# A change to a kernel

A Trainium2 kernel in Tile. Each change is traced through the code before it is run; then its result is given, and at the end why.

## The inputs

From the reference program:

~~~python
D_MODEL = 1024
BATCH = 1
SEQ = 512
DEPTH = 1
DN_HEADS = 8
DN_HEAD_DIM = 128
DN_DIM = DN_HEADS * DN_HEAD_DIM
DN_CHUNK = 64
CONV_WIDTH = 4
SGU_GROUPS = 8
SGU_GROUP_DIM = 128
SGU_DIM = SGU_GROUPS * SGU_GROUP_DIM
SGU_CHUNK = 128
N_GROUPS = 4
EXPERTS_PER_GROUP = 4
N_EXPERTS = N_GROUPS * EXPERTS_PER_GROUP
TOP_K_IN_GROUP = 2
EXPERT_FF = 256
DEEPNORM_ALPHA = (2.0 * DEPTH) ** 0.25
DEEPNORM_BETA = (8.0 * DEPTH) ** -0.25
LN_EPS = 1e-5
NORM_EPS = 1e-6
PROJ_SIZES = (3 * DN_DIM, DN_DIM, DN_HEADS, DN_HEADS, 2 * SGU_DIM, D_MODEL, D_MODEL)
PROJ_DIM = sum(PROJ_SIZES)
kernel_name = "hybrid_deltanet_sgu_hmoe_deepnorm"
_drawn_inputs = setup_inputs
def setup_inputs(seed: int = 0) -> dict:
    key = jax.random.key(seed)
    ks = jax.random.split(key, 24)
    f32 = jnp.float32
    nrm = lambda k, shape, scale: jax.random.normal(k, shape, f32) * scale
    dt = jnp.exp(jax.random.uniform(ks[4], (DEPTH, DN_HEADS), f32,
                                    minval=float(np.log(1e-3)), maxval=float(np.log(1e-1))))
    return {
        "x": nrm(ks[0], (BATCH, SEQ, D_MODEL), 1.0),
        "w_in": nrm(ks[1], (DEPTH, D_MODEL, PROJ_DIM), D_MODEL ** -0.5),
        "conv_w": nrm(ks[2], (DEPTH, CONV_WIDTH, 3 * DN_DIM), CONV_WIDTH ** -0.5),
        "a_log": jnp.log(jax.random.uniform(ks[3], (DEPTH, DN_HEADS), f32, minval=1.0, maxval=16.0)),
        "dt_bias": dt + jnp.log(-jnp.expm1(-dt)),
        "dn_norm_g": 1.0 + nrm(ks[5], (DEPTH, DN_HEAD_DIM), 0.1),
        "w_dn_out": nrm(ks[6], (DEPTH, DN_DIM, D_MODEL), DN_DIM ** -0.5),
        "sgu_ln_g": 1.0 + nrm(ks[7], (DEPTH, SGU_DIM), 0.1),
        "sgu_ln_b": nrm(ks[8], (DEPTH, SGU_DIM), 0.02),
        "spatial_w": nrm(ks[9], (DEPTH, SGU_GROUPS, SGU_CHUNK, SGU_CHUNK), 0.05),
        "spatial_b": 1.0 + nrm(ks[10], (DEPTH, SGU_GROUPS, SGU_CHUNK), 0.1),
        "w_sgu_out": nrm(ks[11], (DEPTH, SGU_DIM, D_MODEL), SGU_DIM ** -0.5),
        "w_out": nrm(ks[12], (DEPTH, D_MODEL, D_MODEL), D_MODEL ** -0.5 * DEEPNORM_BETA),
        "ln1_g": 1.0 + nrm(ks[13], (DEPTH, D_MODEL), 0.1),
        "ln1_b": nrm(ks[14], (DEPTH, D_MODEL), 0.02),
        "router_group_w": nrm(ks[15], (DEPTH, D_MODEL, N_GROUPS), D_MODEL ** -0.5),
        "router_group_b": nrm(ks[16], (DEPTH, N_GROUPS), 0.01),
        "router_expert_w": nrm(ks[17], (DEPTH, D_MODEL, N_EXPERTS), D_MODEL ** -0.5),
        "router_expert_b": nrm(ks[18], (DEPTH, N_EXPERTS), 0.01),
        "expert_w_gate": nrm(ks[19], (DEPTH, N_EXPERTS, D_MODEL, EXPERT_FF), D_MODEL ** -0.5),
        "expert_w_up": nrm(ks[20], (DEPTH, N_EXPERTS, D_MODEL, EXPERT_FF), D_MODEL ** -0.5),
        "expert_w_down": nrm(ks[21], (DEPTH, N_EXPERTS, EXPERT_FF, D_MODEL), EXPERT_FF ** -0.5 * DEEPNORM_BETA),
        "ln2_g": 1.0 + nrm(ks[22], (DEPTH, D_MODEL), 0.1),
        "ln2_b": nrm(ks[23], (DEPTH, D_MODEL), 0.02),
    }
def setup_inputs(seed=0):
    import zlib
    import numpy as np
    out = dict(_drawn_inputs(seed))
    spreads = {}
    factors = {'dn_norm_g': 2.798,
     'sgu_ln_g': 5.025,
     'sgu_ln_b': 45.889,
     'spatial_b': 2.847,
     'router_group_b': 26.886,
     'router_expert_b': 29.559,
     'ln2_b': 2.925}
    for name, (base, spread) in spreads.items():
        noise = np.random.default_rng([zlib.crc32(name.encode()), seed]).standard_normal(out[name].shape)
        drawn = base * np.exp(spread * noise) if base else spread * noise
        out[name] = __import__('jax').numpy.asarray(drawn.astype(out[name].dtype))
    for name, factor in factors.items():
        out[name] = (out[name] * factor).astype(out[name].dtype)
    return out
~~~

## The kernel

This version passes the check below. Parts that the changes do not touch are left out, as marked.

~~~python
import math
from collections import deque
from contextlib import ExitStack
import numpy as np
import concourse.bass as bass
import concourse.tile as tile
from concourse import mybir
from concourse._compat import with_exitstack
F32 = mybir.dt.float32
F32R = mybir.dt.float32r
F16 = mybir.dt.float16
BF16 = mybir.dt.bfloat16
I32 = mybir.dt.int32
AF = mybir.ActivationFunctionType
ALU = mybir.AluOpType
AX = mybir.AxisListType
D = 1024
S = 512
NT = 4
H = 8
KT = 8
NE = 16
FF = 256
ALPHA = 2.0 ** 0.25
LN_EPS = 1e-5
NORM_EPS = 1e-6
NEG = -1e30
CAP = 128
NBLK = S // CAP
COLS = {"q": 0, "k": 1024, "v": 2048, "z": 3072, "ab": 4096, "u": 4112, "vs": 5136, "gdn": 6160, "gsgu": 7184}
@with_exitstack
def body(ctx: ExitStack, tc: tile.TileContext, P: dict, out):
    nc = tc.nc
    V, A, G, T, SP = nc.vector, nc.scalar, nc.gpsimd, nc.tensor, nc.sync
    psA = ctx.enter_context(tc.tile_pool(name="psA", bufs=4, space=bass.MemoryType.PSUM))
    psB = ctx.enter_context(tc.tile_pool(name="psB", bufs=4, space=bass.MemoryType.PSUM))
    dram = ctx.enter_context(tc.tile_pool(name="dram", bufs=1, space=bass.MemoryType.DRAM))
    AKB = 196
    CKB = 11.75
    n_all = int((AKB + CKB) * 256)
    first = nc.sbuf_base
    slab = nc.alloc_sbuf_tensor("slab", [128, n_all], F32)
    base = -(-first // 32) * 32
    uid = [0]
    def place(off, n, dt, parts=128):
        uid[0] += 1
        return nc.alloc_sbuf_tensor_at(f"r{uid[0]}", [parts, n], dt, offset=base + off * 4).ap()
    def shaped(ap, shape):
        names = "abcd"[:len(shape)]
        if len(shape) == 1:
            return ap
        return ap.rearrange(f"p ({' '.join(names)}) -> p {' '.join(names)}", **{n: v for n, v in zip(names[1:], shape[1:])})
    def reg(kb, *shape, dt=F32):
        n = int(np.prod(shape))
        o = int(round(kb * 256))
        assert o + n <= n_all, (kb, shape)
        return shaped(place(o, n, dt), shape)
    def regr(kb, *shape):
        return reg(kb, *shape, dt=F32R)
    def both(kb, *shape):
        return reg(kb, *shape), regr(kb, *shape)
    f_ = lambda ap: ap.bitcast(F32)
    def pa():
        t = psA.tile([128, 512], F32, name="pa")
        return t
    def pb():
        t = psB.tile([128, 512], F32, name="pb")
        return t
    def v3(ap, b=128):
        return ap.rearrange("p (a b) -> p a b", b=b)
    coff = [AKB * 256]
    def carve(off, shape, dt, parts=128):
        half = dt in (F16, BF16)
        n = int(np.prod(shape))
        w = (n + 1) // 2 if half else n
        assert off + w <= n_all, (off, shape)
        return shaped(place(off, n, dt, parts), shape), off + -(-w // 8) * 8
    def cst(*shape, dt=F32, parts=128):
        ap, coff[0] = carve(coff[0], shape, dt, parts)
        return ap
    def temps(kb, limit_kb):
        o = [int(kb * 256)]
        def get(*shape, dt=F32, parts=128):
            ap, o[0] = carve(o[0], shape, dt, parts)
            assert o[0] <= limit_kb * 256, (kb, o)
            return ap
        return get
# ... lines 88 to 91 left out
    V.tensor_scalar(ident, jp, 0.0, None, op0=ALU.is_equal)
    def bcast(src_ap, n):
        return bass.AP(tensor=src_ap.tensor, offset=src_ap.offset, ap=[[0, 128], [1, n]])
    def brow(al, src_ap, n):
        t = al(n)
        SP.dma_start(t, bcast(src_ap, n))
        return t
    XR = reg(104, NT, D)
    XHI = regr(0, KT, S)
    XLO = regr(16, KT, S)
    x_in = P["x"][0].rearrange("(i p) d -> p i d", p=128)
    def xload(n):
        SP.dma_start(XR[:, :, n * 256:n * 256 + 256], x_in[:, :, n * 256:n * 256 + 256])
    xload(0)
    w_in = P["w_in"][0]
    K = tc.keep_in_program_order
    WRAW = [32, 40, 48]
    WHI = [56, 64]
    wcnt = [0]
    def split(raw, lo, hi, eng=V, pin=lambda ins: ins):
        pin(A.activation(hi, raw, AF.Copy))
        pin(eng.tensor_tensor(lo, raw, f_(hi), ALU.subtract))
# ... lines 114 to 128 left out
        def __init__(self, aps):
            self.aps, self.kn = aps, aps[0].shape[1]
        def __getitem__(self, ix):
            p, k, c = ix
            return self.aps[k // self.kn][p, k % self.kn, c]
    def wload(src, fetched=None, pin=lambda ins: ins):
        parts, i = fetched or wfetch(src)
        kn, n = parts[0][0].shape[1:]
        his = [regr(WHI[i % 2] + m * 8 / len(parts), kn, n) for m in range(len(parts))]
        for (raw, lo), hi in zip(parts, his):
            split(raw, lo, hi, V, pin)
        return Pieces(his), Pieces([lo for _, lo in parts])
    def wcol(name, cch):
        return w_in[:, COLS[name] + cch * 256:COLS[name] + (cch + 1) * 256]
    def whalf(src, cg, kh):
        return src[kh * 512:kh * 512 + 512, cg * 512:cg * 512 + 512]
# ... lines 145 to 164 left out
    V.tensor_scalar(upper, jp, 0.0, None, op0=ALU.is_ge)
    ones = cst(128)
    V.memset(ones, 1.0)
    def warm(n):
        p = pb()
        for _ in range(n):
            K(T.matmul(p[:, 0:128], ones, ones, start=True, stop=True))
    def xturn(k):
        p = pb()
        for i in range(NT):
            K(T.transpose(p[:, i * 128:(i + 1) * 128], XR[:, i, k * 128:(k + 1) * 128], ident))
        K(A.activation(XHI[:, k, :], p, AF.Copy))
        K(V.tensor_tensor(XLO[:, k, :], p, f_(XHI[:, k, :]), ALU.subtract))
    def mm3(o, lh, ll, rh, rl, first, last, pin=lambda ins: ins):
        pin(T.matmul(o, lh, rh, start=first, stop=False))
        pin(T.matmul(o, lh, rl, start=False, stop=False))
        pin(T.matmul(o, ll, rh, start=False, stop=last))
    def chan_tile(w, j, rh=None, rl=None, pin=lambda ins: ins):
        whi, wlo = w
        p = pa()
        for k in range(KT):
            mm3(p, whi[:, k, j * 128:(j + 1) * 128], wlo[:, k, j * 128:(j + 1) * 128],
                XHI[:, k, :] if rh is None else rh(k), XLO[:, k, :] if rl is None else rl(k),
                k == 0, k == KT - 1, pin)
        return p
    def tok_half(p, w, i, kh, lh=None, ll=None, cs=slice(0, 512), pin=lambda ins: ins, ks=range(4)):
        whi, wlo = w
        ts = slice(i * 128, (i + 1) * 128)
        for k in ks:
            mm3(p, (XHI if lh is None else lh)[:, kh * 4 + k, ts], (XLO if ll is None else ll)[:, kh * 4 + k, ts],
                whi[:, k, cs], wlo[:, k, cs], kh + k == 0, kh == 1 and k == 3, pin)
    def tok_group(src, cg, use):
        ps = []
        for kh in range(2):
            w = wload(whalf(src, cg, kh))
            for i in range(NT):
                if kh == 0:
                    ps.append(pa())
                tok_half(ps[i], w, i, kh)
                if kh == 1:
                    use(i, ps[i])
    Z = reg(168, NT, D)
    def z_use(cg, pin=lambda ins: ins):
        return lambda i, p: pin(A.activation(Z[:, i, cg * 512:(cg + 1) * 512], p, AF.Silu))
    warm(8)
    pz = [pa() for _ in range(NT)]
    def z_first(w, kh, m):
        for i in range(NT):
            tok_half(pz[i], w, i, kh, pin=K, ks=range(2 * m, 2 * m + 2))
# ... lines 214 to 228 left out
    HC = (H, NT)
# ... lines 230 to 244 left out
    B8 = lambda ap: ap[:, :, None].to_broadcast([128, H, NT])
    magic = cst(1, dt=I32)
    G.iota(magic, pattern=[[0, 1]], base=0x5f3759df, channel_multiplier=0)
    early = [coff[0]]
# ... lines 249 to 252 left out
    A.activation(se, se, AF.Exp, scale=-1.0)
    A.activation(beta, pab[:, 8:16], AF.Exp, scale=-1.0)
    V.tensor_scalar(su, se, 1.0, None, op0=ALU.add)
    A.activation(sl, su, AF.Ln)
    V.tensor_scalar(su, su, 1.0, None, op0=ALU.subtract)
    V.tensor_tensor(su, se, su, ALU.subtract)
    V.tensor_tensor(sl, sl, su, ALU.add)
    V.scalar_tensor_tensor(sl, sx, 0.0, sl, op0=ALU.max, op1=ALU.add)
# ... lines 261 to 263 left out
    V.tensor_scalar(beta, beta, 1.0, None, op0=ALU.add)
# ... lines 265 to 281 left out
    V.tensor_scalar(nG, Gc, -1.0, None, op0=ALU.mult)
    V.tensor_tensor(kd, gl, gc, ALU.subtract)
    A.activation(kd, kd, AF.Exp)
    p = pb()
# ... lines 286 to 288 left out
    gcd = dram.tile([32, 128], F32, name="gcd")
    SP.dma_start(gcd, gcT)
    QK = reg(136, NT, H, 128)
    DM = QK
    KTr = reg(72, H, S)
    QTr = reg(88, H, S)
    VT = reg(104, NT, H, 128)
    AT = reg(120, NT, H, 128)
    XM = reg(152, NT, H, 128)
    YM = AT
    CONV = [192, 194]
    ccnt = [0]
    def scratch(*shape):
        ccnt[0] += 1
        return reg(CONV[ccnt[0] % 2], *shape)
    def conv_silu(p, n, dst):
        acc = scratch(S)
        wc = lambda j: colT[:, j * 24 + n:j * 24 + n + 1]
        A.activation(acc, p, AF.Copy, scale=wc(3))
        for s in (1, 2, 3):
            V.scalar_tensor_tensor(acc[:, s:], p[:, :S - s], wc(3 - s), acc[:, s:], op0=ALU.mult, op1=ALU.add)
        return A.activation(dst, acc, AF.Silu)
# ... lines 311 to 316 left out
    def a_matrix(h):
        p = pkk[h]
        for c in range(NT):
            V.scalar_tensor_tensor(AT[:, c, h], p[:, c * 128:(c + 1) * 128], fk[:, h, c:c + 1], DM[:, c, h],
                                   op0=ALU.mult, op1=ALU.mult)
    for c in range(NT):
        src = bass.AP(tensor=gcd.tensor, offset=gcd.offset + c * 128, ap=[[0, 128], [NT * 128, H], [1, 128]])
        SP.dma_start(DM[:, c], src)
    for h in range(H):
# ... lines 326 to 339 left out
        if h == 1:
            for c in range(NT):
                with tc.issue_after(silu.ins):
                    G.affine_select(out=DM[:, c], in_=DM[:, c], compare_op=ALU.is_ge, fill=NEG, base=0,
                                    pattern=[[0, 8], [1, 128]], channel_multiplier=-1)
# ... lines 345 to 351 left out
    PRD = reg(160, 256)
    XD = reg(184, 32, 32)
    XDT = reg(188, 32, 32)
    dA = dram.tile([4, 32, 32, 32], F32, name="dA")
    dX = dram.tile([4, 32, 32, 32], F32, name="dX")
    dY = dram.tile([4, 32, 32, 32], F32, name="dY")
# ... lines 358 to 369 left out
    for t in range(31):
        n, m = 31 - t, t + 1
        prd = PRD[:, :n * m].rearrange("p (a b) -> p a b", b=m)
        V.tensor_tensor(prd, XD[:, t:t + 1, :m].to_broadcast([128, n, m]),
                        ADt[:, t, m:, None].to_broadcast([128, n, m]), ALU.mult)
        V.tensor_tensor(XD[:, m:, :m], XD[:, m:, :m], prd, ALU.subtract)
    V.tensor_copy(XDT, XD.rearrange("p t s -> p s t"))
    for c in range(2, NT):
# ... lines 378 to 388 left out
    V.tensor_scalar(rs, rs, 0.5, None, op0=ALU.mult)
# ... lines 390 to 410 left out
    def block_q(c, hs):
# ... lines 412 to 423 left out
        else:
            A.activation(xm[:, :, 0:96], v3(p[:, 0:384], 96), AF.Copy)
    def block_level(n, c, hs):
        qm, ym = XM[:, c, hs, 0:n], YM[:, c, hs, 128 - n:128]
        p = pb()
        for u in range(4):
            T.matmul(p[:n, u * n:(u + 1) * n], qm[:, u], ym[:, u], start=True, stop=True)
        pv = v3(p[:n, 0:4 * n], n)
        if n == 96:
            V.tensor_tensor(ym[:n], ym[:n], pv, ALU.subtract)
        elif hs.start:
            A.activation(ym[:n], pv, AF.Copy, scale=-1.0)
        else:
            V.tensor_scalar(ym[:n], pv, -1.0, None, op0=ALU.mult)
    fv = deque([wfetch(wcol("v", 0)), wfetch(wcol("v", 1))])
    for cch in range(4):
        w = wload(None, fv.popleft())
        if cch < 2:
            fv.append(wfetch(wcol("v", cch + 2)))
        for j in range(2):
            h = cch * 2 + j
# ... lines 445 to 462 left out
    SS = reg(184, H, 128)
    QS = reg(188, H, 128)
    KD = reg(192, H, 128)
    B128 = lambda ap: ap[:, :, None].to_broadcast([128, 4, 128])
    for c in range(NT):
# ... lines 468 to 475 left out
        for hh in range(2):
            hs = slice(hh * 4, hh * 4 + 4)
            if c > 0:
# ... lines 479 to 488 left out
                for u in range(4):
                    h = hh * 4 + u
                    A.activation(QS[:, h], p[:, u * 128:(u + 1) * 128], AF.Copy, scale=Gc[:, h, c:c + 1])
            p = pb()
            for u in range(4):
# ... lines 494 to 511 left out
            else:
                A.activation(QK[:, c, hs], v3(p), AF.Copy)
    UG = [both(152 + 2 * gi, S) for gi in range(8)]
    for cch in range(4):
# ... lines 516 to 519 left out
    def rsqrt(y, t, a):
        n = t.shape[1]
        yi, ti = y.bitcast(I32), t.bitcast(I32)
        V.tensor_scalar(yi, ti, 1, None, op0=ALU.logical_shift_right)
        V.tensor_tensor(yi, magic.to_broadcast([128, n]), yi, ALU.subtract)
        for _ in range(3):
            V.tensor_tensor(a, y, y, ALU.mult)
            V.scalar_tensor_tensor(a, a, -0.5, t, op0=ALU.mult, op1=ALU.mult)
            V.scalar_tensor_tensor(y, a, 1.5, y, op0=ALU.add, op1=ALU.mult)
    OHI = regr(72, NT, H, 128)
    OLO = regr(88, NT, H, 128)
    ms, ory, ort = cst(NT, H), cst(NT, H), cst(NT, H)
    early.append(coff[0])
    for c in range(NT):
        for h in range(H):
# ... lines 535 to 540 left out
        for hh in range(2):
            hs = slice(hh * 4, hh * 4 + 4)
            p = pb()
            for u in range(4):
                T.transpose(p[:, u * 128:(u + 1) * 128], QK[:, c, hh * 4 + u], ident)
            A.activation(OHI[:, c, hs], v3(p), AF.Copy, scale=ngc_)
            V.scalar_tensor_tensor(OLO[:, c, hs], v3(p), ngc_, f_(OHI[:, c, hs]), op0=ALU.mult, op1=ALU.subtract)
    VS = reg(104, NT, D)
    for cg in range(2):
        tok_group(w_in[:, COLS["vs"]:COLS["vs"] + D], cg,
                  lambda i, p: A.activation(VS[:, i, cg * 512:(cg + 1) * 512], p, AF.Gelu))
    WSR = reg(120, 8, 128)
    WST = reg(124, 8, 128)
    EG = reg(128, 8, 128)
# ... lines 555 to 557 left out
    for hh in range(2):
        p = pb()
        for u in range(4):
            T.transpose(p[:, u * 128:(u + 1) * 128], WSR[:, hh * 4 + u], ident)
        A.activation(WST[:, hh * 4:hh * 4 + 4], v3(p), AF.Copy)
    SP.dma_start(EG.rearrange("p a b -> p (a b)"), bcast(P["spatial_b"][0], 1024))
    for hh in range(2):
# ... lines 565 to 572 left out
    def ln_part(ap, i, n, parts):
        w = D // parts
        V.bn_stats(st[:, i, n], ap[:, n * w:(n + 1) * w])
    def rstd_steps(c):
        yi = rst.bitcast(I32)
        V.tensor_scalar(yi[:, c], lnt.bitcast(I32)[:, c], 1, None, op0=ALU.logical_shift_right)
        V.tensor_tensor(yi[:, c], magic, yi[:, c], ALU.subtract)
        V.tensor_scalar(lnt[:, c], lnt[:, c], -0.5, None, op0=ALU.mult)
        for _ in range(3):
            V.tensor_scalar(lna[:, c], rst[:, c], rst[:, c], lnt[:, c], op0=ALU.mult, op1=ALU.mult)
            V.tensor_scalar(rst[:, c], lna[:, c], 1.5, rst[:, c], op0=ALU.add, op1=ALU.mult)
    def ln_stats(i, parts):
        V.bn_aggr(mv[:, i], st[:, i, 0:parts])
        c = slice(i, i + 1)
        V.tensor_scalar(lnt[:, c], mv[:, i, 1:2], LN_EPS, None, op0=ALU.add)
        rstd_steps(c)
        V.scalar_tensor_tensor(nmr[:, c], mv[:, i, 0:1], -1.0, rst[:, c], op0=ALU.mult, op1=ALU.mult)
# ... lines 590 to 594 left out
    GHI = regr(136, 8, S)
    SG = [reg(188, 4, 128), reg(190, 4, 128)]
    SIG = [reg(184, S), reg(186, S)]
    w1 = wload(wcol("gdn", 0))
    first_gates, done = [], []
    for j in range(2):
        first_gates.append(chan_tile(w1, j, pin=lambda ins: done.append(ins) or ins))
        A.activation(SIG[j], first_gates[j], AF.Sigmoid)
    for gi in range(8):
        p = pb()
        with tc.issue_after(done[23].ins):
            for i in range(NT):
                T.matmul(p[:, i * 128:(i + 1) * 128], VS[:, i, gi * 128:(gi + 1) * 128], WST[:, gi], start=True,
# ... lines 608 to 612 left out
        G.tensor_tensor(u_, u_, s_.rearrange("p a b -> p (a b)"), ALU.mult)
        A.activation(GHI[:, gi], u_, AF.Copy)
        V.tensor_tensor(gl_, u_, f_(GHI[:, gi]), ALU.subtract)
    YHI = regr(104, 8, S)
    YLO = regr(168, 8, S)
    YT = [reg(188, S), reg(190, S)]
    HT = reg(120, NT, D)
    for i in range(NT):
        SP.dma_start(HT[:, i, :], x_in[:, i, :])
    for cch in range(4):
        cols = slice(cch * 256, (cch + 1) * 256)
# ... lines 624 to 637 left out
        for j in range(2):
# ... lines 639 to 641 left out
            G.tensor_tensor(YT[j], YT[j], SIG[j], ALU.add)
            A.activation(YHI[:, n], YT[j], AF.Copy)
            V.tensor_tensor(YLO[:, n], YT[j], f_(YHI[:, n]), ALU.subtract)
    GR_RAW = [0, 8, 16, 24, 72, 80, 88, 96, 136, 144, 152, 160, 104, 112, 64, 176]
    GR_HI = [56, 32, 40, 48]
    order = []
    for e in range(NE + 1):
        if e < NE:
            order += [(e, 0), (e, 1)]
        if e > 0:
            order.append((e - 1, 2))
    raws, ready = {}, {}
    free, at, nload, last_load = deque(GR_RAW), {}, [0], [None]
    def eload():
        n = nload[0]
        if n >= len(order):
            return
        nload[0] += 1
        e, part = order[n]
        kb = at[n] = free.popleft()
        if part < 2:
            raw, lo = both(kb, 4, 512)
            ks = slice(part * 512, part * 512 + 512)
            SP.dma_start(raw[:, :, 0:FF], P["expert_w_gate"][0][e][ks].rearrange("(k p) f -> p k f", p=128))
            SP.dma_start(raw[:, :, FF:512], P["expert_w_up"][0][e][ks].rearrange("(k p) f -> p k f", p=128))
        else:
            raw, lo = both(kb, 2, D)
            last_load[0] = SP.dma_start(raw, P["expert_w_down"][0][e].rearrange("(k p) d -> p k d", p=128))
        raws[order[n]] = raw, lo
    def esplit(n, later=False):
        if n >= len(order):
            return
        e, part = order[n]
        raw, lo = raws[order[n]]
        kb = GR_HI[n % len(GR_HI)]
        hi = regr(kb, 4, 512) if part < 2 else regr(kb, 2, D)
        ready[order[n]] = hi, lo
        halves = (slice(0, 2), slice(2, 4)) if part < 2 else (slice(0, 1), slice(1, 2))
        for s in halves:
            K(A.activation(hi[:, s], raw[:, s], AF.Copy))
        def rest():
            for s in halves:
                K(V.tensor_tensor(lo[:, s], raw[:, s], f_(hi[:, s]), ALU.subtract))
        if later:
            return rest
        rest()
    LNR = reg(184, 2, D)
    def ln_rows(gname, bname, dst):
        SP.dma_start(dst[:, 0], bcast(P[gname][0], D))
        SP.dma_start(dst[:, 1], bcast(P[bname][0], D))
# ... lines 692 to 694 left out
    SP.dma_start(wr[:, :, 4:20], P["router_expert_w"][0].rearrange("(k p) n -> p k n", p=128))
    late = temps(early[0] / 256, early[1] / 256)
    rb = late(20)
    SP.dma_start(rb[:, 0:4], bcast(P["router_group_b"][0], 4))
# ... lines 699 to 706 left out
    T.matmul(p[:, 0:40], ones, wrs, start=True, stop=True)
    gsb = late(2, 20)
    V.tensor_copy(gsb[:, 0], p[:, 0:20])
    V.tensor_tensor(gsb[:, 1], p[:, 20:40], rb, ALU.add)
    wo = P["w_out"][0]
    wq, po = {}, {}
    def out_half(cg, i, kh, cs=slice(0, 512)):
        if kh == 0:
            po[cg, i] = pa()
        p = po[cg, i][:, 0:cs.stop - cs.start]
        tok_half(p, wq[cg, kh], i, kh, YHI, YLO, cs, *([K] if cg else []))
        if kh == 1:
            hc = HT[:, i, cg * 512 + cs.start:cg * 512 + cs.stop]
            V.scalar_tensor_tensor(hc, hc, ALPHA, p, op0=ALU.mult, op1=ALU.add)
            V.bn_stats(st[:, i, cg + (cs.start > 0)], hc)
    for cg in range(2):
        for kh in range(2):
            wq[cg, kh] = wload(whalf(wo, cg, kh))
            if cg == 0:
                for i in range(NT):
                    out_half(0, i, kh)
    for n in range(12):
        eload()
    hD = dram.tile([S, D], F32, name="hD")
    lg = late(NT, 20)
    lgT = late(128, parts=20)
    lgb = late(20)
    rt = temps(48, 54)
    jp2 = rt(128, dt=I32)
    G.iota(jp2, pattern=[[1, 128]], base=0, channel_multiplier=-1)
    upper_s = late(128, dt=BF16)
    V.tensor_scalar(upper_s, jp2, 0.0, None, op0=ALU.is_gt)
    ones_b = late(128, dt=BF16)
    V.memset(ones_b, 1.0)
    iof, irb, pid = late(16), late(128, dt=BF16), late(1)
    G.iota(iof, pattern=[[1, 16]], base=0, channel_multiplier=0, allow_small_or_imprecise_dtypes=True)
    G.iota(irb, pattern=[[1, 128]], base=0, channel_multiplier=0, allow_small_or_imprecise_dtypes=True)
    G.iota(pid, pattern=[[0, 1]], base=0, channel_multiplier=1, allow_small_or_imprecise_dtypes=True)
    below, places = late(4, 4), late(2, 4)
    G.iota(below, pattern=[[1, 4], [-1, 4]], base=0, channel_multiplier=0, allow_small_or_imprecise_dtypes=True)
    V.tensor_scalar(below, below, 0.0, None, op0=ALU.is_gt)
    G.iota(places, pattern=[[1, 2], [1, 4]], base=-3, channel_multiplier=0, allow_small_or_imprecise_dtypes=True)
    eps1 = late(1)
    G.memset(eps1, LN_EPS)
    lns = late(NT)
    A.activation(lns[:, 0:1], eps1, AF.Sqrt)
    PT = [reg(192 + n, 2, 128) for n in range(4)]
    RO = reg(54, NT, 2, 128, dt=BF16)
    EO, EA, rk2 = cst(NT, 2, 16), cst(NT, 16, dt=BF16), cst(NT, 2)
    TE = late(NT, 2, 2, 16, dt=BF16)
    cmp, ra, rb_, oh2, s16 = rt(5, 4, 4), rt(5, 4), rt(5, 4), rt(2, 5, 4), rt(16)
    def normalize(i, w):
        a, b = HT[:, i, 0:w], HT[:, i, w:D]
        A.activation(b, b, AF.Identity, scale=rst[:, i:i + 1], bias=nmr[:, i:i + 1])
        G.tensor_tensor(b, b, LNR[:, 0, w:D], ALU.mult)
        G.tensor_tensor(b, b, LNR[:, 1, w:D], ALU.add)
        V.scalar_tensor_tensor(a, a, rst[:, i:i + 1], LNR[:, 1, 0:w], op0=ALU.mult, op1=ALU.add)
    ptc, plg, ptl = [0], [], {}
    def transposes(i, cch):
        p = pb()
        for u in range(2):
            k = cch * 2 + u
            K(T.transpose(p[:, u * 128:(u + 1) * 128], HT[:, i, k * 128:(k + 1) * 128], ident))
        ptl[i, cch] = PT[ptc[0] % 4]
        ptc[0] += 1
        A.activation(ptl[i, cch], v3(p[:, 0:256]), AF.Copy)
    def logits_part(i, cch):
        if not plg:
            plg.append(pa())
        lp = plg[0][32 * i:32 * i + 20, 0:128]
        for u in range(2):
            k = cch * 2 + u
            K(T.matmul(lp, wrg[:, k, :], ptl[i, cch][:, u], start=k == 0, stop=k == KT - 1))
        if cch == 3:
            A.activation(lgT, lp, AF.Copy)
    def rank_one_hot(ro, rk, i):
        for n in range(2):
            V.tensor_scalar(ro[:, i, n], irb, rk[:, i, n:n + 1], None, op0=ALU.is_equal)
    def finish(i):
        w = 384 if i < NT - 1 else D
        plt[i] = pb()
# ... lines 788 to 791 left out
        V.tensor_scalar(lnt[:, c], mv[:, i, 1:2], -0.5, -0.5 * LN_EPS, op0=ALU.mult, op1=ALU.add)
        a, b = HT[:, i, 0:w], HT[:, i, w:D]
        V.scalar_tensor_tensor(a, a, mv[:, i, 0:1], LNR[:, 0, 0:w], op0=ALU.subtract, op1=ALU.mult)
        V.reciprocal(rst[:, c], lns[:, c])
        V.tensor_scalar(lna[:, c], rst[:, c], rst[:, c], lnt[:, c], op0=ALU.mult, op1=ALU.mult)
# ... lines 797 to 802 left out
        V.scalar_tensor_tensor(a, a, rst[:, i:i + 1], LNR[:, 1, 0:w], op0=ALU.mult, op1=ALU.add)
        stored[i] = SP.dma_start(hD[i * 128:(i + 1) * 128], HT[:, i])
    def choose(i):
        V.scalar_tensor_tensor(lgb, gsb[:, 0], nmr[:, i:i + 1], gsb[:, 1], op0=ALU.mult, op1=ALU.add)
        V.scalar_tensor_tensor(lg[:, i], plt[i][:, :20], rst[:, i:i + 1], lgb, op0=ALU.mult, op1=ALU.add)
        gj = lambda ap: ap.rearrange("p (g j) -> p g j", j=4)
        lj = gj(lg[:, i])
        full = [128, 5, 4, 4]
        V.tensor_tensor(cmp, lj[:, :, None, :].to_broadcast(full), lj[:, :, :, None].to_broadcast(full), ALU.is_ge)
        V.tensor_tensor(cmp, cmp, below[:, None].to_broadcast(full), ALU.mult)
        V.tensor_reduce(ra, cmp, axis=AX.X, op=ALU.add)
        V.tensor_reduce(rb_, cmp.rearrange("p g j k -> p g k j"), axis=AX.X, op=ALU.add)
        V.tensor_tensor(ra, ra, rb_, ALU.subtract)
        V.tensor_tensor(oh2, ra[:, None].to_broadcast([128, 2, 5, 4]),
                        places[:, :, None].to_broadcast([128, 2, 5, 4]), ALU.is_le)
        goh = oh2[:, 0, 0, :, None].to_broadcast([128, 4, 4])
        V.tensor_tensor(gj(EA[:, i]), oh2[:, 1, 1:5], goh, ALU.mult)
        V.tensor_tensor(gj(EO[:, i, 0]), oh2[:, 0, 1:5], goh, ALU.mult)
        V.tensor_tensor(EO[:, i, 1], EA[:, i], EO[:, i, 0], ALU.subtract)
    def ranks(i):
        p = pb()
        for m in range(i + 1):
            K(T.matmul(p[:, 0:16], upper_s if m == i else ones_b, EA[:, m], start=m == 0, stop=m == i))
        for n in range(2):
            V.scalar_tensor_tensor(s16, EO[:, i, n], 1.0, p[:, 0:16], op0=ALU.mult, op1=ALU.mult,
                                   accum_out=rk2[:, i, n:n + 1])
        rank_one_hot(RO, rk2, i)
        V.tensor_scalar(TE[:, i, :, 0], EO[:, i], float(128 * i), None, op0=ALU.mult)
        V.tensor_scalar(TE[:, i, :, 1], EO[:, i], pid, None, op0=ALU.mult)
    stored, plt = {}, {}
    for step in """c0a t00 t10 t01 c0b l00 l10 l01 t11 t20 t30 c1a l11 l20 l30 t02 t03 t21 t31 c1b l02 l03 l21 l31 c2a f0 g0 t12
                   t13 c2b l12 l13 r0 e0a f1 g1 t22 t23 e0b l22 l23 r1 e1a f2 t32 e1b g2 l32 r2
                   t33 l33 f3 g3 w8 r3""".split():
        kind, v = step[0], [int(x) for x in step[1:3] if x.isdigit()]
        if kind == "c":
            out_half(1, v[0], int(step[2] == "b"))
        elif kind == "e":
            out_half(1, NT - 1, int(step[2] == "b"), slice(v[0] * 256, v[0] * 256 + 256))
        else:
            {"t": transposes, "l": logits_part, "f": finish, "g": choose, "r": ranks, "w": warm}[kind](*v)
    eload()
    with tc.issue_after(stored[NT - 1].ins):
        eload()
    nxt = [2]
    def splits(n=1):
        for _ in range(n):
            esplit(nxt[0])
            nxt[0] += 1
    NL = 12
    sli, idx, gsl = cst(NT, 2, dt=I32), cst(16, dt=I32), cst(16)
    rke = cst(NE - NL, NT)
    rkv = rke.rearrange("p e i -> p i e")
    def rank_tokens(dst, ro):
        p = pb()
        for i in range(NT):
            for n in range(2):
                for m in range(2):
                    K(T.matmul(p[:, 0:16], ro[:, i, n], TE[:, i, n, m], start=i + n + m == 0,
                               stop=i == NT - 1 and n + m == 2))
        V.tensor_copy(dst, p[:, 0:16])
    p = pb()
    for i in range(NT):
        K(T.matmul(p[:, 0:16], ones_b, EA[:, i], start=i == 0, stop=i == NT - 1))
    rank_tokens(idx, RO)
    cmx = rt(1)
    V.tensor_reduce(cmx, p[:, 0:16], axis=AX.X, op=ALU.max)
    cmi = cst(1, dt=I32)
    rks = V.tensor_copy(cmi, cmx)
    XG = [reg(o, D) for o in (184, 188, 192, 0, 4)]
    def gather(e):
        if e < NE:
            return G.indirect_dma_start(out=XG[e % 5], out_offset=None, in_=hD,
                                        in_offset=bass.IndirectOffsetOnAxis(ap=idx[:, e:e + 1], axis=0))
    earlier = esplit(0, True)
    gather(0)
    second = gather(1)
    gt = cst(NT, 2)
    ge, pg, gm = rt(NT, 4), rt(NT), rt(NT)
    ml, e2, t1, eid, s32 = rt(NT, 2), rt(NT), rt(NT), cst(NT, 2), rt(NT, 2, 16)
    with tc.issue_after(rks.ins):
        V.tensor_reduce(gm, lg[:, :, 0:4], axis=AX.X, op=ALU.max)
        V.tensor_tensor(ge, lg[:, :, 0:4], gm[:, :, None].to_broadcast([128, NT, 4]), ALU.subtract)
        A.activation(ge, ge, AF.Exp)
        V.tensor_reduce(pg, ge, axis=AX.X, op=ALU.add)
        V.tensor_scalar(pg, pg, ALPHA, None, op0=ALU.mult)
        V.tensor_tensor(s32, EO, lg[:, :, None, 4:20].to_broadcast([128, NT, 2, 16]), ALU.mult)
        V.tensor_reduce(ml, s32, axis=AX.X, op=ALU.add)
        V.tensor_tensor(e2, ml[:, :, 1], ml[:, :, 0], ALU.subtract)
        A.activation(e2, e2, AF.Exp)
        V.scalar_tensor_tensor(t1, e2, 1.0, pg, op0=ALU.add, op1=ALU.mult)
        V.reciprocal(gt[:, :, 0], t1)
        V.tensor_tensor(gt[:, :, 1], gt[:, :, 0], e2, ALU.mult)
        V.tensor_tensor(s32, EO, iof[:, None, None, :].to_broadcast([128, NT, 2, 16]), ALU.mult)
        V.tensor_reduce(eid, s32, axis=AX.X, op=ALU.add)
    yO = dram.tile([(NBLK - 1) * NE * CAP, D], F32, name="yO")
    iD = dram.tile([NE * (NBLK - 1), CAP, 1], I32, name="iD")
    with tc.issue_after(second.ins):
        most = nc.values_load(cmi[0:1, 0:1], min_val=0, max_val=S,
                              skip_runtime_bounds_check_because="a count of tokens")
    gto = cst(NT, 2)
    with tc.If(most > CAP):
        OW, OX, OXT, OY = reg(40, 2048), reg(192, D), reg(48, KT, 128), reg(192, D)
        OS, OFT = reg(52, FF), reg(53, FF)
        ORO = reg(48, NT, 2, 128, dt=BF16)
        oidx, ork, oi = cst(NBLK - 1, 16, dt=I32), cst(NT, 2), cst(1, dt=I32)
        V.tensor_scalar(gto, rk2, float(CAP), None, op0=ALU.is_ge)
        V.tensor_tensor(gto, gt, gto, ALU.mult)
        for b in range(1, NBLK):
            V.tensor_scalar(ork, rk2, float(CAP * b), None, op0=ALU.subtract)
            for i in range(NT):
                rank_one_hot(ORO, ork, i)
            rank_tokens(oidx[:, b - 1], ORO)
            SP.dma_start(iD.rearrange("(e b) p o -> p b (e o)", b=NBLK - 1)[:, b - 1], oidx[:, b - 1])
        with tc.For_i(0, NE, 1) as eo:
            wex = lambda nm, r: P[nm][0][bass.ds(eo, 1)].rearrange("o (k p) f -> p (o k) f", p=128)[:, r]
            for b in range(1, NBLK):
                SP.dma_start(oi, iD[bass.ds(eo * (NBLK - 1) + (b - 1), 1)].rearrange("b p o -> p (b o)"))
                G.indirect_dma_start(out=OX, out_offset=None, in_=hD,
                                     in_offset=bass.IndirectOffsetOnAxis(ap=oi[:, 0:1], axis=0))
                for hh in range(2):
                    p = pb()
                    for u in range(4):
                        k = hh * 4 + u
                        T.transpose(p[:, u * 128:(u + 1) * 128], OX[:, k * 128:(k + 1) * 128], ident)
                    V.tensor_copy(OXT[:, hh * 4:hh * 4 + 4], v3(p))
                p = pa()
                OGU = OW.rearrange("p (k f) -> p k f", f=512)
                for hh in range(2):
                    ks = slice(hh * 4, hh * 4 + 4)
                    SP.dma_start(OGU[:, :, 0:FF], wex("expert_w_gate", ks))
                    SP.dma_start(OGU[:, :, FF:512], wex("expert_w_up", ks))
                    for k in range(4):
                        T.matmul(p, OXT[:, hh * 4 + k], OGU[:, k], start=hh + k == 0, stop=hh * 4 + k == KT - 1)
                A.activation(OS, p[:, 0:FF], AF.Silu)
                V.tensor_tensor(OS, OS, p[:, FF:512], ALU.mult)
                p = pb()
                for f in range(2):
                    T.transpose(p[:, f * 128:(f + 1) * 128], OS[:, f * 128:(f + 1) * 128], ident)
                V.tensor_copy(OFT, p[:, 0:256])
                OD = OW.rearrange("p (k d) -> p k d", d=D)
                SP.dma_start(OD, wex("expert_w_down", slice(0, 2)))
                for n in range(2):
                    p = pa()
                    ns = slice(n * 512, (n + 1) * 512)
                    for f in range(2):
                        T.matmul(p, OFT[:, f * 128:(f + 1) * 128], OD[:, f, ns], start=f == 0, stop=f == 1)
                    V.tensor_copy(OY[:, ns], p)
                SP.dma_start(yO[bass.ds(eo * ((NBLK - 1) * CAP) + (b - 1) * CAP, CAP)], OY)
        osl, oslf = cst(NT, 2, dt=I32), cst(NT, 2)
        V.tensor_scalar(oslf, rk2, float(-CAP), 0.0, op0=ALU.add, op1=ALU.max)
        V.scalar_tensor_tensor(oslf, eid, float((NBLK - 1) * CAP), oslf, op0=ALU.mult, op1=ALU.add)
        V.tensor_copy(osl, oslf)
        for i in range(NT):
            for n in range(2):
                G.indirect_dma_start(out=OX, out_offset=None, in_=yO,
                                     in_offset=bass.IndirectOffsetOnAxis(ap=osl[:, i, n:n + 1], axis=0))
                V.scalar_tensor_tensor(HT[:, i], OX, gto[:, i, n:n + 1], HT[:, i], op0=ALU.mult, op1=ALU.add)
    A.activation(gto[:, 0, 0:1], ones[:, 0:1], AF.Silu)
    SGB = cst(FF)
    later = esplit(1, True)
    behind = V.memset(gto[:, 0, 1:2], 0.0)
    with tc.issue_after(behind.ins):
        earlier()
        K(V.memset(SGB[0:4], 0.0))
        GE, GB = cst(NT, 2, 16), cst(NT, 2, 3, 16, dt=BF16)
        V.tensor_tensor(GE, EO, gt[:, :, :, None].to_broadcast([128, NT, 2, 16]), ALU.mult)
        for n in range(3):
            V.tensor_copy(GB[:, :, :, n], GE)
            if n < 2:
                V.tensor_tensor(GE, GE, GB[:, :, :, n], ALU.subtract)
        ZROW = NL * CAP
        slf, ovr = cst(NT, 2), cst(NT, 2)
        V.tensor_scalar(ovr, rk2, float(CAP), None, op0=ALU.is_ge)
        V.scalar_tensor_tensor(slf, eid, float(CAP), rk2, op0=ALU.mult, op1=ALU.add)
        V.scalar_tensor_tensor(slf, ovr, float(ZROW), slf, op0=ALU.mult, op1=ALU.add)
        V.tensor_scalar(sli, slf, float(ZROW), None, op0=ALU.min)
        rs4 = cst(NT, NE - NL, 2)
        V.tensor_tensor(rs4.rearrange("p i e n -> p i n e"), EO[:, :, :, NL:NE],
                        rk2[:, :, :, None].to_broadcast([128, NT, 2, NE - NL]), ALU.mult)
        V.tensor_reduce(rkv, rs4, axis=AX.X, op=ALU.add)
        V.scalar_tensor_tensor(rkv, EA[:, :, NL:NE], -1.0, rkv, op0=ALU.add, op1=ALU.add)
    XGH, XGL = regr(168, KT, 128), regr(172, KT, 128)
    FHH = cst(2, 128, dt=F32R)
    FHL = carve(mixer_only, (2, 128), F32R)[0]
    yD = dram.tile([ZROW + 1, D], F32, name="yD")
    Y_LAST, yo = [], {}
    E0 = 3
    def store(e):
        SP.dma_start(yD[e * CAP:(e + 1) * CAP], yo[e])
    OHT = [regr(o, S) for o in (188, 190, 192, 194)]
    def turn(e, hh):
        if e >= NE:
            return
        p = pb()
        for u in range(4):
            k = hh * 4 + u
            K(T.transpose(p[:, u * 128:(u + 1) * 128], XG[e % 5][:, k * 128:(k + 1) * 128], ident))
        hs = slice(hh * 4, hh * 4 + 4)
        K(A.activation(XGH[:, hs], v3(p), AF.Copy))
        K(V.tensor_tensor(XGL[:, hs], v3(p), f_(XGH[:, hs]), ALU.subtract))
    pgu = {}
    used, owed, kept = [0], [0], deque()
    def release():
        n = used[0]
        used[0] += 1
        if n == 0:
            return
        if owed[0]:
            owed[0] -= 1
            kept.extend((at[n], at[n] + 4))
        else:
            free.append(at[n])
            eload()
    def kmm3(*args):
        K(T.matmul(args[0], args[1], args[3], start=args[5], stop=False))
        K(T.matmul(args[0], args[1], args[4], start=False, stop=False))
        K(T.matmul(args[0], args[2], args[3], start=False, stop=args[6]))
    def gate_up(e, part):
        if e >= NE:
            return
        if part == 0:
            pgu[e] = pa()
        wh, wl = ready[(e, part)]
        for k in range(4):
            kk = part * 4 + k
            kmm3(pgu[e], XGH[:, kk], XGL[:, kk], wh[:, k], wl[:, k], kk == 0, kk == KT - 1)
        release()
    def down(e, n):
        wh, wl = ready[(e, 2)]
        p = pa()
        ns = slice(n * 512, (n + 1) * 512)
        for f in range(2):
# ... lines 1035 to 1038 left out
        if e >= NL:
            if n == 0:
                kb = free.popleft()
                Y_LAST.append((regr(kb, D), regr(kb + 4, D)))
            yh, yl = Y_LAST[e - NL]
            K(A.activation(yh[:, ns], p, AF.Copy, scale=w_))
            K(V.scalar_tensor_tensor(yl[:, ns], p, w_, f_(yh[:, ns]), op0=ALU.mult, op1=ALU.subtract))
            return
        if n == 0:
            yo[e] = reg(kept.popleft(), D) if e >= E0 else XG[(e + 2) % 5]
        K(A.activation(yo[e][:, ns], p, AF.Copy, scale=w_))
        if n == 1 and e < E0:
            store(e)
    def swiglu(e):
        if e < NE:
            K(A.activation(SGB, pgu[e][:, 0:FF], AF.Silu))
            K(V.tensor_tensor(SGB, SGB, pgu[e][:, FF:512], ALU.mult))
    acc = {}
    def rows_of_last(i, n, ms, pool=pb):
        if ms[0] == 0:
            acc[i, n] = pool()
        for m in ms:
            for y in Y_LAST[m]:
                K(T.matmul(acc[i, n], OHT[m][:, i * 128:(i + 1) * 128], y[:, n * 512:(n + 1) * 512],
                           start=m == 0 and y is Y_LAST[m][0], stop=m == NE - NL - 1 and y is Y_LAST[m][1]))
    EPS2 = LN_EPS / ALPHA ** 2
    eps2 = cst(1)
    G.memset(eps2, EPS2)
    eload()
    gather(2)
    zeros = K(SP.dma_start(yD[ZROW:ZROW + 1].rearrange("o (a b) -> (o a) b", b=FF), SGB[0:4]))
    with tc.issue_after(zeros.ins):
        eload()
    later()
# ... lines 1073 to 1075 left out
    gate_up(0, 0)
    gather(3)
    gather(4)
    p = pb()
    for i in range(NT):
        for n in range(2):
            T.matmul(p[:, 0:48], RO[:, i, n], GB[:, i, n].rearrange("p a b -> p (a b)"),
                     start=i + n == 0, stop=i == NT - 1 and n == 1)
    V.tensor_copy(gsl, p[:, 0:16])
# ... lines 1085 to 1092 left out
    rkD = dram.tile([(NE - NL) * NT, 128], BF16, name="rkD")
    p = pb()
    T.transpose(p[:(NE - NL) * NT, :128], rke.rearrange("p e i -> p (e i)"), ident)
    rkT = cst(128, parts=(NE - NL) * NT, dt=BF16)
    A.activation(rkT, p[:(NE - NL) * NT, :128], AF.Copy)
    SP.dma_start(rkD, rkT)
    for e in range(NE):
        if E0 <= e < NL and (e == E0 or not (e - E0) % 2 == 0):
            owed[0] += 1
        gate_up(e + 1, 0)
        if e == NE - 2:
            LNR2 = reg(free.pop(), 2, D)
            ln_rows("ln2_g", "ln2_b", LNR2)
        if e < NE - 2:
            splits()
        p = pb()
        for f in range(2):
            K(T.transpose(p[:, f * 128:(f + 1) * 128], SGB[:, f * 128:(f + 1) * 128], ident))
        K(A.activation(FHH, v3(p[:, 0:256]), AF.Copy))
        K(V.tensor_tensor(FHL, v3(p[:, 0:256]), f_(FHH), ALU.subtract))
        turn(e + 2, 0)
        if e == NE - 1:
            for n in range(2):
                K(V.tensor_tensor(HT[:, 0], HT[:, 0], YG[0][n], ALU.add))
            rows_of_last(1, 0, (0, 1))
        gate_up(e + 1, 1)
        splits()
        turn(e + 2, 1)
        if e <= E0:
            gather(e + 5)
        if e == E0:
            gather(e + 6)
        if e >= E0:
            gather(e + 7)
        if e == E0:
            kept_rk = kept.popleft()
            OHR = reg(kept_rk, NE - NL, NT, 128, dt=BF16)
            SP.dma_start(OHR, bass.AP(tensor=rkD.tensor, offset=rkD.offset,
                                      ap=[[0, 128], [NT * 128, NE - NL], [128, NT], [1, 128]]))
        swiglu(e + 1)
        splits()
        down(e, 0)
        down(e, 1)
        if e == NE - 2:
            rows_of_last(0, 0, (0, 1))
            rows_of_last(0, 1, (0, 1))
        if NL - 2 <= e < NE - 2:
            m = e - NL + 2
            K(V.tensor_scalar(OHT[m], OHR[:, m].rearrange("p i t -> p (i t)"), pid, None, op0=ALU.is_equal))
        if e == NL:
            with tc.issue_after(last_load[0].ins):
                for m in range(E0, NL):
                    store(m)
        if e == NE - 3:
            YG = [yo[m] for m in range(E0, NL)] + [reg(kept_rk, D)]
# ... lines 1148 to 1150 left out
            YG = [YG[i * 2:i * 2 + 2] for i in range(NT)]
            for i in range(NT):
                for n in range(2):
                    K(G.indirect_dma_start(out=YG[i][n], out_offset=None, in_=yD,
                                           in_offset=bass.IndirectOffsetOnAxis(ap=sli[:, i, n:n + 1], axis=0)))
            for i in range(1, NT):
                for n in range(2):
                    if i + n > 1:
                        K(G.tensor_tensor(HT[:, i], HT[:, i], YG[i][n], ALU.add))
    out_v = out.rearrange("b (i p) d -> p (b i) d", p=128)
    lsm, lnm, lss, lsd = cst(NT, 2), cst(NT), cst(NT), cst(NT)
    K(A.activation(lsd[:, 0:1], eps2, AF.Sqrt))
    JUNK, HA = reg(56, D), reg(32, NT, D)
    def total(i):
        for n in range(2):
            h_ = HT[:, i, n * 512:(n + 1) * 512]
            K(V.scalar_tensor_tensor(h_, acc[i, n], 1.0, h_, op0=ALU.mult, op1=ALU.add, accum_out=lsm[:, i, n:n + 1]))
        K(V.tensor_scalar(lnm[:, i:i + 1], lsm[:, i, 0:1], lsm[:, i, 1:2], -1.0 / D, op0=ALU.add, op1=ALU.mult))
        K(A.activation(JUNK, HT[:, i], AF.Square, bias=lnm[:, i:i + 1], accum_out=lss[:, i:i + 1]))
        K(A.activation(lsd[:, i:i + 1], lss[:, i:i + 1], AF.Sqrt, scale=1.0 / D, bias=eps2))
    def inv_std(i):
        c = slice(i, i + 1)
        K(V.tensor_scalar(lnt[:, c], lss[:, c], -0.5 / D, -0.5 * EPS2, op0=ALU.mult, op1=ALU.add))
        K(V.reciprocal(rst[:, c], lsd[:, c]))
        K(V.tensor_scalar(lna[:, c], rst[:, c], rst[:, c], lnt[:, c], op0=ALU.mult, op1=ALU.mult))
        K(V.tensor_scalar(rst[:, c], lna[:, c], 1.5, rst[:, c], op0=ALU.add, op1=ALU.mult))
        K(V.tensor_tensor(nmr[:, c], lnm[:, c], rst[:, c], ALU.mult))
    def half1(i, w):
        K(V.scalar_tensor_tensor(HA[:, i, 0:w], HT[:, i, 0:w], lnm[:, i:i + 1], LNR2[:, 0, 0:w], op0=ALU.add, op1=ALU.mult))
    def half2(i, w):
        a, b = HA[:, i, 0:w], HT[:, i, w:D]
        K(A.activation(b, b, AF.Identity, scale=rst[:, i:i + 1], bias=nmr[:, i:i + 1]))
        K(V.scalar_tensor_tensor(a, a, rst[:, i:i + 1], LNR2[:, 1, 0:w], op0=ALU.mult, op1=ALU.add))
        K(G.tensor_tensor(b, b, LNR2[:, 0, w:D], ALU.mult))
        K(G.tensor_tensor(b, b, LNR2[:, 1, w:D], ALU.add))
        SP.dma_start(out_v[:, i, 0:w], a)
        SP.dma_start(out_v[:, i, w:D], b)
# ... lines 1188 to 1191 left out
    ALL = tuple(range(NE - NL))
    for i, n, pool in ((1, 1, pa), (2, 0, pa), (2, 1, pa), (3, 0, pa), (3, 1, pb)):
        rows_of_last(i, n, ALL, pool)
    W2 = [512, 576, 704, 832]
    total(0)
    K(V.tensor_tensor(HT[:, 1], HT[:, 1], YG[1][0], ALU.add))
    half1(0, W2[0])
    for i in range(NT):
# ... lines 1200 to 1205 left out
_INS = ["x", "w_in", "conv_w", "a_log", "dt_bias", "dn_norm_g", "w_dn_out", "sgu_ln_g", "sgu_ln_b", "spatial_w",
        "spatial_b", "w_sgu_out", "w_out", "ln1_g", "ln1_b", "router_group_w", "router_group_b", "router_expert_w",
        "router_expert_b", "expert_w_gate", "expert_w_up", "expert_w_down", "ln2_g", "ln2_b"]
def kernel(**inputs):
    import concourse.bacc as bacc
    from concourse.bass_utils import run_bass_kernel_spmd
    nc = bacc.Bacc("TRN2", target_bir_lowering=False, num_devices=1)
    arrays, params = {}, {}
    for name in _INS:
        a = np.ascontiguousarray(inputs[name])
        arrays[f"in_{name}_dram"] = a
        params[name] = nc.dram_tensor(f"in_{name}_dram", a.shape, mybir.dt.from_np(a.dtype), kind="ExternalInput").ap()
    out = nc.dram_tensor("out_0_dram", (1, S, D), F32, kind="ExternalOutput").ap()
    with tile.TileContext(nc) as tc:
        body(tc, params, out)
    r = run_bass_kernel_spmd(nc, [arrays], core_ids=[0])
    return r.results[0]["out_0_dram"]
~~~

## The check

Each version is built for the chip and then run in the instruction-level simulator with its race detector on. The run must end, and the outputs must be finite and agree with the reference within bounds. A version can fail by a data race, a semaphore race, a deadlock, NaN or inf, wrong values, a read of memory that it has not written, or a refusal by the build. The simulator fills memory that was never written with NaN and refuses most reads of bytes that still belong to an earlier tile. Tile gives a tile its slot at its first write; tiles of one tag take their slots in the order in which the code first writes them, while other ready work may be reordered; a deadlock over slots is found when the kernel is built.

## Change 1, to the kernel above

~~~diff
--- before.py
+++ after.py
@@ -754,6 +754,7 @@
     RO = reg(54, NT, 2, 128, dt=BF16)
     EO, EA, rk2 = cst(NT, 2, 16), cst(NT, 16, dt=BF16), cst(NT, 2)
     TE = late(NT, 2, 2, 16, dt=BF16)
+    OH0 = reg(56, NT, 128)
     cmp, ra, rb_, oh2, s16 = rt(5, 4, 4), rt(5, 4), rt(5, 4), rt(2, 5, 4), rt(16)
     def normalize(i, w):
         a, b = HT[:, i, 0:w], HT[:, i, w:D]
@@ -827,19 +828,27 @@
             V.scalar_tensor_tensor(s16, EO[:, i, n], 1.0, p[:, 0:16], op0=ALU.mult, op1=ALU.mult,
                                    accum_out=rk2[:, i, n:n + 1])
         rank_one_hot(RO, rk2, i)
+        V.tensor_scalar(OH0[:, i], RO[:, i, 0], EO[:, i, 0, 0:1], None, op0=ALU.mult)
+        V.scalar_tensor_tensor(OH0[:, i], RO[:, i, 1], EO[:, i, 1, 0:1], OH0[:, i], op0=ALU.mult, op1=ALU.add)
         V.tensor_scalar(TE[:, i, :, 0], EO[:, i], float(128 * i), None, op0=ALU.mult)
         V.tensor_scalar(TE[:, i, :, 1], EO[:, i], pid, None, op0=ALU.mult)
+    p0 = []
+    def dispatch(i):
+        for n in range(2):
+            if i == 0:
+                p0.append(pa())
+            K(T.matmul(p0[n], OH0[:, i], HT[:, i, n * 512:(n + 1) * 512], start=i == 0, stop=i == NT - 1))
     stored, plt = {}, {}
     for step in """c0a t00 t10 t01 c0b l00 l10 l01 t11 t20 t30 c1a l11 l20 l30 t02 t03 t21 t31 c1b l02 l03 l21 l31 c2a f0 g0 t12
                    t13 c2b l12 l13 r0 e0a f1 g1 t22 t23 e0b l22 l23 r1 e1a f2 t32 e1b g2 l32 r2
-                   t33 l33 f3 g3 w8 r3""".split():
+                   t33 l33 f3 g3 d0 d1 d2 r3 d3""".split():
         kind, v = step[0], [int(x) for x in step[1:3] if x.isdigit()]
         if kind == "c":
             out_half(1, v[0], int(step[2] == "b"))
         elif kind == "e":
             out_half(1, NT - 1, int(step[2] == "b"), slice(v[0] * 256, v[0] * 256 + 256))
         else:
-            {"t": transposes, "l": logits_part, "f": finish, "g": choose, "r": ranks, "w": warm}[kind](*v)
+            {"t": transposes, "l": logits_part, "f": finish, "g": choose, "r": ranks, "d": dispatch}[kind](*v)
     eload()
     with tc.issue_after(stored[NT - 1].ins):
         eload()
@@ -852,6 +861,9 @@
     sli, idx, gsl = cst(NT, 2, dt=I32), cst(16, dt=I32), cst(16)
     rke = cst(NE - NL, NT)
     rkv = rke.rearrange("p e i -> p i e")
+    XG = [reg(o, D) for o in (184, 188, 192, 0, 4)]
+    K(A.activation(XG[0][:, 0:512], p0[0], AF.Copy))
+    K(V.tensor_copy(XG[0][:, 512:D], p0[1]))
     def rank_tokens(dst, ro):
         p = pb()
         for i in range(NT):
@@ -868,13 +880,11 @@
     V.tensor_reduce(cmx, p[:, 0:16], axis=AX.X, op=ALU.max)
     cmi = cst(1, dt=I32)
     rks = V.tensor_copy(cmi, cmx)
-    XG = [reg(o, D) for o in (184, 188, 192, 0, 4)]
     def gather(e):
         if e < NE:
             return G.indirect_dma_start(out=XG[e % 5], out_offset=None, in_=hD,
                                         in_offset=bass.IndirectOffsetOnAxis(ap=idx[:, e:e + 1], axis=0))
     earlier = esplit(0, True)
-    gather(0)
     second = gather(1)
     gt = cst(NT, 2)
     ge, pg, gm = rt(NT, 4), rt(NT), rt(NT)
@@ -895,7 +905,7 @@
         V.tensor_tensor(s32, EO, iof[:, None, None, :].to_broadcast([128, NT, 2, 16]), ALU.mult)
         V.tensor_reduce(eid, s32, axis=AX.X, op=ALU.add)
     yO = dram.tile([(NBLK - 1) * NE * CAP, D], F32, name="yO")
-    iD = dram.tile([NE * (NBLK - 1), CAP, 1], I32, name="iD")
+    iD = dram.tile([(NBLK - 1) * NE, CAP, 1], I32, name="iD")
     with tc.issue_after(second.ins):
         most = nc.values_load(cmi[0:1, 0:1], min_val=0, max_val=S,
                               skip_runtime_bounds_check_because="a count of tokens")
@@ -904,19 +914,20 @@
         OW, OX, OXT, OY = reg(40, 2048), reg(192, D), reg(48, KT, 128), reg(192, D)
         OS, OFT = reg(52, FF), reg(53, FF)
         ORO = reg(48, NT, 2, 128, dt=BF16)
-        oidx, ork, oi = cst(NBLK - 1, 16, dt=I32), cst(NT, 2), cst(1, dt=I32)
+        oidx, ork, oi = cst(16, dt=I32), cst(NT, 2), cst(1, dt=I32)
         V.tensor_scalar(gto, rk2, float(CAP), None, op0=ALU.is_ge)
         V.tensor_tensor(gto, gt, gto, ALU.mult)
-        for b in range(1, NBLK):
-            V.tensor_scalar(ork, rk2, float(CAP * b), None, op0=ALU.subtract)
+        V.tensor_copy(ork, rk2)
+        with tc.For_i(0, NBLK - 1, 1) as bo:
+            V.tensor_scalar(ork, ork, float(CAP), None, op0=ALU.subtract)
             for i in range(NT):
                 rank_one_hot(ORO, ork, i)
-            rank_tokens(oidx[:, b - 1], ORO)
-            SP.dma_start(iD.rearrange("(e b) p o -> p b (e o)", b=NBLK - 1)[:, b - 1], oidx[:, b - 1])
+            rank_tokens(oidx, ORO)
+            SP.dma_start(iD[bass.ds(bo * NE, NE)].rearrange("e p o -> p (e o)"), oidx)
         with tc.For_i(0, NE, 1) as eo:
             wex = lambda nm, r: P[nm][0][bass.ds(eo, 1)].rearrange("o (k p) f -> p (o k) f", p=128)[:, r]
-            for b in range(1, NBLK):
-                SP.dma_start(oi, iD[bass.ds(eo * (NBLK - 1) + (b - 1), 1)].rearrange("b p o -> p (b o)"))
+            with tc.For_i(0, NBLK - 1, 1) as bo:
+                SP.dma_start(oi, iD[bass.ds(bo * NE + eo, 1)].rearrange("b p o -> p (b o)"))
                 G.indirect_dma_start(out=OX, out_offset=None, in_=hD,
                                      in_offset=bass.IndirectOffsetOnAxis(ap=oi[:, 0:1], axis=0))
                 for hh in range(2):
@@ -947,7 +958,7 @@
                     for f in range(2):
                         T.matmul(p, OFT[:, f * 128:(f + 1) * 128], OD[:, f, ns], start=f == 0, stop=f == 1)
                     V.tensor_copy(OY[:, ns], p)
-                SP.dma_start(yO[bass.ds(eo * ((NBLK - 1) * CAP) + (b - 1) * CAP, CAP)], OY)
+                SP.dma_start(yO[bass.ds(eo * ((NBLK - 1) * CAP) + bo * CAP, CAP)], OY)
         osl, oslf = cst(NT, 2, dt=I32), cst(NT, 2)
         V.tensor_scalar(oslf, rk2, float(-CAP), 0.0, op0=ALU.add, op1=ALU.max)
         V.scalar_tensor_tensor(oslf, eid, float((NBLK - 1) * CAP), oslf, op0=ALU.mult, op1=ALU.add)
~~~

### Trace

1. The hunks, in order.
 - Setup: adds `OH0 = reg(56, NT, 128)`, 512 F32 per partition at 56 to 58 KB of the slab.
 - `ranks(i)`: two V instructions write `OH0[:, i]` from `RO` and `EO`. A new `dispatch(i)` multiplies `OH0[:, i]` with `HT[:, i]` into two `pa()` banks. The step list drops `w8` and adds `d0 d1 d2` before `r3` and `d3` after it.
 - After the steps: `XG` is defined earlier, and `XG[0]` (184 to 188 KB) is filled from `p0` by A and V.
 - `gather(0)` is removed.
 - `iD` goes from (e b) order to (b e) order.
 - The overflow block: `oidx` shrinks to 16 columns; both `for b` loops become `For_i`; `ork` is decremented by `CAP` per trip; the `yO` row uses `bo`.

2. Place of `OH0`. `reg(56, ...)` gives float offset 14336, 512 floats long, ending at 58 KB. `RO = reg(54, NT, 2, 128, dt=BF16)` is 1024 BF16 = 2048 bytes, so it ends exactly at 56 KB. `rt = temps(48, 54)` ends at 54. No overlap with either. Which other names lie at 56? Among them are `WHI = [56, 64]` and `GR_HI = [56, 32, 40, 48]`. Question: is either live when `OH0` is written?

3. `GR_HI[0]` is written by `esplit(0, True)`, after the step list and after `d3`, so `OH0` has been read by then in program order. That one closes.

4. `WHI`. `wload` places the rounded weights with `regr(WHI[i % 2] + m * 8 / len(parts), kn, n)`. For a `whalf` source, 4 k-tiles of 512 columns make 8 KB. `wq[1, 0]` and `wq[1, 1]` are the last two `wload` calls and follow each other in the `for kh in range(2)` loop. How `wfetch` hands out `i` is in the lines left out; if it counts fetches, as `WHI[i % 2]` implies, one of the two is in 56 to 64 and the other in 64 to 72. Both must be live at once, since `out_half(1, i, 0)` and `out_half(1, i, 1)` alternate for every `i` in the step list; this working use needs two distinct `WHI` slots, and there are only two. So 56 KB holds one of them whichever parity applies. The first k-tile of that half fills 56 to 58 KB: exactly the bytes of `OH0`. Whether the fetch has one piece or two, piece 0 begins at 56 and its k = 0 is there.

5. When is it last read? The order around `r0` is `c2a f0 g0 t12 t13 c2b l12 l13 r0 e0a f1 g1 t22 t23 e0b l22 l23 r1 e1a f2 t32 e1b g2 l32 r2`.
 - `c2b` is the last use by tokens 256 to 383.
 - `r0` then writes `OH0[:, 0]`, 128 floats at 56.0 to 56.5 KB. Those are columns 0 to 127 of k = 0 of the half that lives there.
 - `e0a` is `out_half(1, 3, 0, slice(0, 256))`, which calls `tok_half` for k = 0 to 3 with `cs` = 0:256 on `wq[1, 0]`. `e0b` does the same on `wq[1, 1]`.
 So if the slot holds `wq[1, 0]`, `e0a` reads `OH0[:, 0]` in place of weights; if it holds `wq[1, 1]`, `e0b` does. Both follow `r0`.
 - `r1` writes columns 128 to 255 after `e0b`, and `e1a`/`e1b` read columns 256 to 511. `r2` writes columns 256 to 383 after `e1b`. `r3` comes later still. Only `OH0[:, 0]` does damage.

6. Could scheduling save it? The e-step matmuls are pinned by `K`. The slab names overlap by address throughout this kernel, and Tile derives order from accesses. The V writes of `OH0[:, 0]` come after the reads of `c2b` and before those of `e0a`/`e0b` in program order, so the matmuls are made to wait and then read the new bytes. If that overlap were not tracked, the same bytes would be an unordered access. Since every reused region here rests on tracking, the ordered reading is the likely one.

7. Size of the damage. `OH0[:, 0]` has a 1 only for those of the first 128 tokens that chose expert 0, and 0 elsewhere. The true high parts have scale about 1024^-0.5 * 8^-0.25 = 0.0186. For tokens 384 to 511 and output columns 512 to 639, 128 of the 1024 products per sum lose their high part, and some columns gain terms with weight 1. The low part stays and is tiny. The missing sum is about sqrt(128) * 0.0186 = 0.21 times a mixer value, against a residual of order 1.19. Through `HT[:, 3]` this enters the normalization, router logits and experts. All is finite.

8. Could the build refuse instead? The matmul reads those bytes as F32R while V wrote them as F32. The Trainium skill does not say that a producer must be F32R. That leaves some weight on H.

9. `dispatch`. `p0` takes two `pa()` tiles in `d0`. `plg` was last read at `l33`, the `po[1, 3]` uses at `e1b`; four slots suffice. Each output is 512 F32 = one 2 KB bank, in line with the Trainium skill's PSUM page on one matmul output per bank. `start=i == 0` clears each bank's own bits once; the two groups are in different banks. `OH0[:, i]` is fully written in `ranks(i)` before `d_i`: `d0 d1 d2` follow `r2`, `d3` follows `r3`. `HT[:, i]` has passed `finish(i)`. Both operands are plain F32. Rows above the count become zero, where the gather gave some token; harmless for unused ranks.

10. `XG[0]` at 184 overlaps `LNR` (184 to 192), whose last reader is `f3`, earlier in program order. A and V read different PSUM banks. `gather(1)` uses 188, untouched by the new copies. `second` remains defined.

11. Overflow block. `ork` starts as `rk2`; trips give rk2 − 128, − 256, − 384, as `CAP * b` did. `iD` is written at rows bo * 16 to bo * 16 + 15 and read at bo * 16 + eo: max 2 * 16 + 15 = 47 of 48 rows. `yO` rows: eo * 384 + bo * 128, max 15 * 384 + 256 + 128 = 6144, the full extent. The old `(b - 1)` equals `bo`. `oidx` is whole at each store. Indices agree.

12. Weighing. The certain fault is step 5: `OH0[:, 0]` lands on live `w_out` high parts between `c2b` and `e0a`/`e0b`. It occurs in the main path on every schedule and yields finite errors in the last 128 tokens. A refusal over F32R producers or an untracked overlap is possible but unsupported. The forecast is wrong values.

Verdict before the run: it gives wrong values (chance of passing: 4 in 100).

### Result

The version read memory that it had not written, or went out of bounds.

~~~text
RuntimeError: Attempt to read data for sbuf tensor r271_4194 (id: 277) accessed memory that's potentially conflicting with
  - r321_4282 (line 47, id: 327)
~~~

## Trying a fix

Steps 4 and 5 found this: the refused read of r271_4194 (id 277) is likely that of the live w_out high part, and r321_4282 (line 47, id 327) likely `OH0`. `OH0` needs 2 KB free from `r0` to `d3`; the `rt` region can give it.

~~~diff
--- before.py
+++ after.py
@@ -755,5 +755,5 @@
     EO, EA, rk2 = cst(NT, 2, 16), cst(NT, 16, dt=BF16), cst(NT, 2)
     TE = late(NT, 2, 2, 16, dt=BF16)
-    OH0 = reg(56, NT, 128)
+    OH0 = rt(NT, 128)
     cmp, ra, rb_, oh2, s16 = rt(5, 4, 4), rt(5, 4), rt(5, 4), rt(2, 5, 4), rt(16)
     def normalize(i, w):
~~~

`rt` covers 48 to 54 KB, 1536 words. Its printed takers use 504 and `OH0` adds 512, so 1016 fit, apart from `RO` at 54 and the weights at 56. The first version already writes `jp2` and `RO` in the 48 to 56 KB slot, which suggests that it is dead. The overflow block reuses 48 only after `d3`. What remains at risk is that block's new nested loops and their two-register addresses, never reached so far. Chance of passing: 80 in 100.

The patched version passed the check.

The run confirms that `OH0` off 56 to 58 KB removes the refused read, and that the rest of the change passes the check; the patched version was not run on a chip. The patch cures the fault and gives up no part of the change: by the printed lines, 1016 of the region's 1536 words are taken. Whether the overflow branch ran is not shown, so its new loops are not proven. That the 48 to 54 KB bytes hold no live raw weights by `r0` rests on the left-out lines of `wfetch` and on this run.

## Why change 1 failed

The deciding rule is the check's sentence on reads of bytes that belong to another tile: here a read through an older tensor met bytes that `OH0` had taken, and the simulator refused it. Order between the write of `OH0[:, 0]` and the reads of `e0a` and `e0b` does not lift it. Before the change nothing newer lay on the high parts at 56 until `esplit(0, True)`, which comes after the whole step list.

A chip would be harmed: by the code's own addresses, one-hots replace live `w_out` values once `r0` has run before those reads. The chip's numbers are not run.

The trace in hindsight. Steps 4 and 5 reached the real overlap, its bytes and its reads, and hold on recount. Step 6 went wrong: "the matmuls are made to wait and then read the new bytes". It assumed that ordering makes the access legal for the simulator, and never tested the read against the check's sentence on bytes that belong to another tile. `place` calls `nc.alloc_sbuf_tensor_at` for every `reg`, so the weights and `OH0` are separate tensors at one address. That printed line, with the check's text, pointed to a refusal at the read, before any output could be compared. Step 12 then called wrong values the certain outcome and listed only a build refusal and an untracked overlap as alternatives, leaving out the refused read. The damage estimate in step 7 describes what a chip might compute; it is not run.

To carry over. When a new fixed-address tensor is placed in a reused slab, list every later read, through the older names, of data that was put on those bytes before its first write. If one covers bytes that the new tensor has written by then, this checker refuses that read in most cases, even where it is ordered after the new write.
